# A change to a kernel

A Trainium2 kernel in raw Bass. Each change is traced through the code before it is run; then its result is given, and at the end why.

## The inputs

From the reference program:

~~~python
D_MODEL = 1024
BATCH = 1
SEQ = 512
DEPTH = 2
DEC_BATCH = 1
DEC_SEQ = 32
PAST_LEN = 256
CHUNK = 64
A_PAST_CHUNKS = 8
N_HEADS_A = 8
HEAD_DIM_A = 64
REL_MIN = -(CHUNK - 1)
REL_MAX = 2 * CHUNK
N_REL = REL_MAX - REL_MIN + 1
N_HEADS_B = 4
HEAD_K_B = 64
HEAD_V_B = 128
GATE_RANK = 16
GATE_NORM = 16.0
CONV_W = 31
D_FF = 4 * D_MODEL
N_AB_LAYERS = (DEPTH + 1) // 2
N_C_LAYERS = DEPTH // 2
EPS = 1e-6
WA = N_HEADS_A * HEAD_DIM_A
KB = N_HEADS_B * HEAD_K_B
VB = N_HEADS_B * HEAD_V_B
P_AB = 3 * WA + 2 * KB + 2 * VB + GATE_RANK
kernel_name = "chunk_band_gla_conformer_hybrid_step"
_drawn_inputs = setup_inputs
def setup_inputs(seed: int = 0) -> dict:
    key = jax.random.key(seed)
    ks = jax.random.split(key, 32)
    def nrm(k, shape, scale):
        return jax.random.normal(k, shape, jnp.float32) * scale
    la_len = min(A_PAST_CHUNKS * CHUNK, PAST_LEN)
    return {
        "x_prompt": nrm(ks[0], (BATCH, SEQ, D_MODEL), 1.0),
        "x_sample": nrm(ks[1], (DEC_BATCH, DEC_SEQ, D_MODEL), 1.0),
        "cache_a_k": nrm(ks[2], (N_AB_LAYERS, DEC_BATCH, la_len, N_HEADS_A, HEAD_DIM_A), 1.0),
        "cache_a_v": nrm(ks[3], (N_AB_LAYERS, DEC_BATCH, la_len, N_HEADS_A, HEAD_DIM_A), 1.0),
        "state_b": nrm(ks[4], (N_AB_LAYERS, DEC_BATCH, N_HEADS_B, HEAD_K_B, HEAD_V_B), 0.5),
        "cache_c": nrm(ks[5], (N_C_LAYERS, DEC_BATCH, CONV_W - 1, D_MODEL), 0.5),
        "norm_mix_g": 1.0 + nrm(ks[6], (DEPTH, D_MODEL), 0.02),
        "norm_ffn_g": 1.0 + nrm(ks[7], (DEPTH, D_MODEL), 0.02),
        "w_in_ab": nrm(ks[8], (N_AB_LAYERS, D_MODEL, P_AB), D_MODEL ** -0.5),
        "a_q_norm_g": 1.0 + nrm(ks[9], (N_AB_LAYERS, HEAD_DIM_A), 0.02),
        "a_k_norm_g": 1.0 + nrm(ks[10], (N_AB_LAYERS, HEAD_DIM_A), 0.02),
        "a_rel_bias": nrm(ks[11], (N_AB_LAYERS, N_HEADS_A, N_REL), 0.5),
        "b_gate_w_up": nrm(ks[12], (N_AB_LAYERS, GATE_RANK, KB), GATE_RANK ** -0.5),
        "b_gate_b": nrm(ks[13], (N_AB_LAYERS, KB), 0.1),
        "b_out_norm_g": 1.0 + nrm(ks[14], (N_AB_LAYERS, HEAD_V_B), 0.02),
        "w_out_ab": nrm(ks[15], (N_AB_LAYERS, D_MODEL, D_MODEL), D_MODEL ** -0.5),
        "c_w_pw1": nrm(ks[16], (N_C_LAYERS, D_MODEL, 2 * D_MODEL), D_MODEL ** -0.5),
        "c_b_pw1": nrm(ks[17], (N_C_LAYERS, 2 * D_MODEL), 0.02),
        "c_w_dw": nrm(ks[18], (N_C_LAYERS, CONV_W, D_MODEL), CONV_W ** -0.5),
        "c_b_dw": nrm(ks[19], (N_C_LAYERS, D_MODEL), 0.02),
        "c_ln_g": 1.0 + nrm(ks[20], (N_C_LAYERS, D_MODEL), 0.02),
        "c_ln_b": nrm(ks[21], (N_C_LAYERS, D_MODEL), 0.02),
        "c_w_pw2": nrm(ks[22], (N_C_LAYERS, D_MODEL, D_MODEL), D_MODEL ** -0.5),
        "c_b_pw2": nrm(ks[23], (N_C_LAYERS, D_MODEL), 0.02),
        "w_ffn_up": nrm(ks[24], (DEPTH, D_MODEL, D_FF), D_MODEL ** -0.5),
        "w_ffn_down": nrm(ks[25], (DEPTH, D_FF, D_MODEL), D_FF ** -0.5),
    }
def setup_inputs(seed=0):
    import zlib
    import numpy as np
    out = dict(_drawn_inputs(seed))
    spreads = {}
    factors = {'a_q_norm_g': 111.813,
     'b_out_norm_g': 16.531,
     'c_b_dw': 3.75,
     'c_ln_g': 141.157,
     'c_ln_b': 126.556,
     'c_b_pw2': 96.759,
     'norm_ffn_g': 5.043,
     'a_rel_bias': 4.889}
    for name, (base, spread) in spreads.items():
        noise = np.random.default_rng([zlib.crc32(name.encode()), seed]).standard_normal(out[name].shape)
        drawn = base * np.exp(spread * noise) if base else spread * noise
        out[name] = __import__('jax').numpy.asarray(drawn.astype(out[name].dtype))
    for name, factor in factors.items():
        out[name] = (out[name] * factor).astype(out[name].dtype)
    return out
~~~

## The kernel

This version passes the check below. Parts that the changes do not touch are left out, as marked.

~~~python
from contextlib import ExitStack
import concourse.bass as bass
from concourse import mybir
F32 = mybir.dt.float32
F32R = mybir.dt.float32r
ACT = mybir.ActivationFunctionType
ALU = mybir.AluOpType
AX = mybir.AxisListType
P = 128
D = 1024
KT = D // P
SEQ, DEC = 512, 32
TOK = SEQ + DEC
# ... lines 14 to 17 left out
HA, DA = 8, 64
HB, DKB, DVB = 4, 64, 128
PAST = 256
NREL = 192
RANK = 16
CONV = 31
PAD = CONV - 1
CW = SEQ + PAD + DEC + 2
PE_TAPS = 14
PAIRS = PE_TAPS // 2
LAST_PAIR = (PE_TAPS, PE_TAPS + 1)
CROSS = LAST_PAIR[1] + 1 - PAIRS
# ... lines 30 to 38 left out
X_MIX0, X_CAT, X_FFN0, X_MIX1, X_FFN1 = (8 * n for n in range(5))
V_MIX, V_FFN, V_B1, V_BDW, V_LNG, V_LNB, V_B2, V_GB, V_ON, V_QG, V_KG = 0, 16, 32, 48, 56, 64, 72, 80, 82, 83, 84
V_N = 85
# ... lines 42 to 48 left out
def hybrid_kernel(nc, x_prompt, x_sample, cache_a_k, cache_a_v, state_b, cache_c, norm_mix_g, norm_ffn_g,
# ... lines 50 to 56 left out
    def sem(name):
        return ctx.enter_context(nc.semaphore(name))
    resid = sb(ctx, "resid", [P, KT, TOK])
# ... lines 60 to 68 left out
    ident = sb(ctx, "ident", [P, P])
    ones = sb(ctx, "ones", [P, P])
# ... lines 71 to 73 left out
    vec_rows = sb(ctx, "vec_rows", [V_N, P])
    vecs = sb(ctx, "vecs", [P, V_N])
    g_qk = sb(ctx, "g_qk", [P, 8])
    eps = sb(ctx, "eps", [P, 1])
    w_dw = sb(ctx, "w_dw", [P, KT, CONV])
    dw_swap = sb(ctx, "dw_swap", [P, KT, CROSS])
    cc_T = sb(ctx, "cc_T", [P, KT, PAD])
# ... lines 81 to 88 left out
    no_use = sb(ctx, "no_use", [P, 1])
    with ExitStack() as over:
        x_h = sb(over, "x_h", [P, KT, TOK], F32R)
        x_l = sb(over, "x_l", [P, KT, TOK], F32R)
# ... lines 93 to 102 left out
    with ExitStack() as over:
        sb(over, "under_x", [P, 2, KT, TOK])
        with ExitStack() as mix:
            x_rows = sb(mix, "x_rows", [P, TT + 1, D])
            dw_rows = sb(mix, "dw_rows", [CONV, D])
            dw_cross = sb(mix, "dw_cross", [CROSS, D])
            cc_rows = sb(mix, "cc_rows", [PAD, D])
        with ExitStack() as mix:
            proj = sb(mix, "proj", [P, N_PROJ, TOK])
            lr = sb(mix, "lr", [RANK, TOK])
            with ExitStack() as part:
                qk_sq = sb(part, "qk_sq", [P, 8, TOK])
                wlr = sb(part, "wlr", [P, KT, RANK])
                wlr_h = sb(part, "wlr_h", [P, KT, P], F32R)
                wlr_l = sb(part, "wlr_l", [P, KT, P], F32R)
            with ExitStack() as part:
                bias = sb(part, "bias", [P, 4, 512])
                cv_rows = sb(part, "cv_rows", [P, 2, HA * DA])
# ... lines 121 to 135 left out
    ccn = [a[0:PAD].rearrange("p k t -> p (k t)")[:, 0:D] for a in (relu, relu2)]
# ... lines 137 to 142 left out
    last_rows = proj[0:HA, N_PROJ - 2:N_PROJ, :].rearrange("p a t -> p (a t)")
    rel, rel_u = last_rows[:, 0:NREL], last_rows[:, NREL:NREL + 640].rearrange("p (o n) -> p o n", o=1)
# ... lines 145 to 147 left out
    spare = resid[:].rearrange("p k t -> p (k t)")
    v_rows = spare[:, 0:(TT + 1) * HA * DA].rearrange("p (c n) -> p c n", n=HA * DA)
    ck_T = spare[:, 2560:2560 + 4 * PAST].rearrange("p (a t) -> p a t", t=PAST)
    resid_dram = nc.dram_tensor("resid_scratch", (P, KT * TOK), F32, kind="Internal").ap()
    ps = ctx.enter_context(nc.psum_tensor("ps", [P, 8, 512], F32))
    rel_dram = nc.dram_tensor("rel_scratch", (HA, 640), F32, kind="Internal").ap()
    def slot(m):
        return ps[:, 2 * m:2 * m + 2, 0:HALF]
    def flat(m):
        return ps[:, 2 * m:2 * m + 2, :].rearrange("p a b -> p (a b)")
# ... lines 158 to 162 left out
        return slice(c * P, c * P + (P if c < TT else DEC))
    def frames_back(c):
        return slice(TOK - frames(c).stop, TOK - frames(c).start)
    def width(c):
        return P if c < TT else DEC
    x_landed = [sem(f"x_landed{c}") for c in range(TT + 1)]
    gains_landed, rows_landed = sem("gains_landed"), sem("rows_landed")
# ... lines 170 to 176 stand in the diff
    vec_ready = sem("vec_ready")
    gemm_done = sem("gemm_done")
    slot_free = [sem("slot_free0"), sem("slot_free1")]
    sq_ready, sumsq_step, ms_ready, std_ready, rstd_ready = (sem(n) for n in (
        "sq_ready", "sumsq_step", "ms_ready", "std_ready", "rstd_ready"))
    xn_ready, xh_ready, xl_ready = sem("xn_ready"), sem("xh_ready"), sem("xl_ready")
    relu2_done, hidh_done, hidl_done = sem("relu2_done"), sem("hidh_done"), sem("hidl_done")
    wlr_hi, wlr_lo = sem("wlr_hi"), sem("wlr_lo")
    qk_sq_ready, qk_ms, qk_std, qk_norm = (sem(n) for n in ("qk_sq_ready", "qk_ms", "qk_std", "qk_norm"))
    resid_saved, resid_back = sem("resid_saved"), sem("resid_back")
    lev_ready = [sem("lev_ready0"), sem("lev_ready1")]
    rel_built, rel_stored, bias_landed, bias_ready = (sem(n) for n in (
        "rel_built", "rel_stored", "bias_landed", "bias_ready"))
    lr_done, lr_ready, gate_done, gate_abs, gate_min, gate_ln, bt_ready, eb_ready = (sem(n) for n in (
        "lr_done", "lr_ready", "gate_done", "gate_abs", "gate_min", "gate_ln", "bt_ready", "eb_ready"))
    rows_T = sem("rows_T")
    rows_out = [sem("rows_out_a"), sem("rows_out_v")]
    inverse_ready = sem("inverse_ready")
    silu_done, rows_made = sem("silu_done"), sem("rows_made")
    pair_zero, masks_ready, corners_ready = (sem(n) for n in ("pair_zero", "masks_ready", "corners_ready"))
    score_done, score_read, nmax_ready, exp_done, prob_ready, probT_done, probT_ready, o_done, o_copied = (
        sem(n) for n in ("score_done", "score_read", "nmax_ready", "exp_done", "prob_ready", "probT_done",
                         "probT_ready", "o_done", "o_copied"))
    lev_diff, lev_exp, kd_diff, kd_exp, kd_ready, kd_T, kd_rows_ready = (sem(n) for n in (
        "lev_diff", "lev_exp", "kd_diff", "kd_exp", "kd_ready", "kd_T", "kd_rows_ready"))
    pairs_done, picked, kv_done, state_ready, ob_done, ob_ready = (sem(n) for n in (
        "pairs_done", "picked", "kv_done", "state_ready", "ob_done", "ob_ready"))
    ob_sq, ob_gated, ob_ms, ob_std, ob_rstd, ob_spread, ob_cat = (sem(n) for n in (
        "ob_sq", "ob_gated", "ob_ms", "ob_std", "ob_rstd", "ob_spread", "ob_cat"))
    diag_ready, taps_done = sem("diag_ready"), sem("taps_done")
    glu_edges, conv_step, conv_ready, cvmean, cv_centred, cv_sq, cv_var, cv_std, cv_norm, cv_silu = (
        sem(n) for n in ("glu_edges", "conv_step", "conv_ready", "cvmean", "cv_centred", "cv_sq",
                         "cv_var", "cv_std", "cv_norm", "cv_silu"))
    cv_hi, cv_lo, swapped = sem("cv_hi"), sem("cv_lo"), [sem("swapped0"), sem("swapped1")]
    edges_T, edges_out = sem("edges_T"), sem("edges_out")
    y_ready, y_T, y_stage = sem("y_ready"), sem("y_T"), sem("y_stage")
    y_stored = [sem("y_stored0"), sem("y_stored1")]
    a_step, v_step, p_step = sem("a_step"), sem("v_step"), sem("p_step")
    stored = sem("stored")
    def sum_flat(n):
        return ps[:, 4 + 2 * n:6 + 2 * n, :].rearrange("p a b -> p (a b)")
    TURNS = 5 * HA // 2
# ... lines 219 to 245 left out
    CH = CW // 2
# ... lines 247 to 263 left out
    def _(sp):
# ... lines 265 to 268 left out
        def load_parameters():
            for at, n, src in ((V_B1, 16, as_rows(c_b_pw1)), (V_BDW, 8, as_rows(c_b_dw)), (V_LNG, 8, as_rows(c_ln_g)),
                               (V_LNB, 8, as_rows(c_ln_b)), (V_B2, 8, as_rows(c_b_pw2)), (V_GB, 2, as_rows(b_gate_b)),
                               (V_ON, 1, b_out_norm_g)):
                sp.dma_start(vec_rows[at:at + n, :], src).then_inc(rows_landed, 16)
            for at, src in ((V_QG, a_q_norm_g), (V_KG, a_k_norm_g)):
                for b in range(2):
                    sp.dma_start(vec_rows[at:at + 1, b * DA:(b + 1) * DA], src).then_inc(rows_landed, 16)
            sp.dma_start(wlr[:], w_view(w_in_ab[0])[:, :, N_PROJ * P:N_PROJ * P + RANK]).then_inc(rows_landed, 16)
            sp.dma_start(dw_rows[:], c_w_dw[0]).then_inc(rows_landed, 16)
            for h in range(2):
                to, of = (a.rearrange("t (k h c) -> t k h c", h=2, c=P // 2) for a in (
                    dw_cross[:], c_w_dw[0, PAIRS:PAIRS + CROSS]))
                sp.dma_start(to[:, :, h, :], of[:, :, 1 - h, :]).then_inc(rows_landed, 16)
            sp.dma_start(cc_rows[:], cache_c[0, 0]).then_inc(rows_landed, 16)
            sp.dma_start(gate_w[:], b_gate_w_up[0]).then_inc(rows_landed, 16)
            sp.dma_start(rel, a_rel_bias[0]).then_inc(rows_landed, 16)
            sp.dma_start(state_s[:], state_b[0, 0].rearrange("(a b) k v -> (b k) a v", b=2)).then_inc(rows_landed, 16)
# ... lines 287 to 296 left out
        def columns(w, at=0):
            v = w_view(w)
            return lambda n: v[:, :, bass.ds(n * 256 + at, 256)]
# ... lines 300 to 315 left out
            sp.dma_start(y_sample[0][:, k * P:(k + 1) * P], y_rows[0:DEC, k % 2, TT, :])\
                .then_inc(y_stored[k % 2], 16)
        for n in range(2):
            sp.wait_ge(y_stored[n], 32 * (KT // 2))
    @block.gpsimd
    def _(pool):
        steps = [0]
        def own(ins):
# ... lines 324 to 330 stand in the diff
        pool.memset(wlr_l[:].bitcast(F32), 0.0)
        pool.memset(mean_ha[:], 0.0)
        own(pool.memset(ident[:], 0.0))
        own(pool.affine_select(out=ident[:], in_=ident[:], compare_op=ALU.not_equal, fill=1.0, base=0,
                               pattern=[[-1, P]], channel_multiplier=1))
        own(pool.memset(mean_ha[0:DA, 0:DA], 1.0 / DA))
        pool.memset(mean_ha[DA:P, DA:P], 1.0 / DA).then_inc(consts, 1)
        pool.wait_ge(consts, 1)
# ... lines 339 to 354 left out
        own(pool.memset(masks[:], 0.0))
        for n, w in enumerate(levels()[2:]):
            second = masks[:, n, :].rearrange("p (a h c) -> p a h c", h=2, c=w)[:, :, 1, :]
            own(pool.memset(second, 1.0))
            own(pool.affine_select(out=second, in_=second, compare_op=ALU.is_ge, fill=0.0, base=0,
                                   pattern=[[-2 * w, P // (2 * w)], [0, w]], channel_multiplier=1))
            own(pool.affine_select(out=second, in_=second, compare_op=ALU.is_ge, fill=0.0, base=w - 1,
# ... lines 362 to 365 left out
        pool.wait_ge(xl_ready, KT)
        pool.dma_start(resid_dram, spare).then_inc(resid_saved, 16)
        pool.wait_ge(rel_built, 3)
        pool.dma_start(rel_dram, last_rows[:, NREL:NREL + 640]).then_inc(rel_stored, 16)
# ... lines 370 to 383 left out
        own(pool.memset(mean_row[:], 0.0))
# ... lines 385 to 412 left out
        pool.wait_ge(gemm_done, tile0(U_PW1))
        pool.memset(glu[:, :, 0:PAD], 0.0).then_inc(glu_edges, 1)
        pool.tensor_copy(glu[:, :, PAD + SEQ:PAD + SEQ + PAD], cc_T[:]).then_inc(glu_edges, 1)
        pool.memset(glu[:, :, FW - 2:FW], 0.0).then_inc(glu_edges, 1)
        pool.tensor_tensor(fold[:], ident[:, 0:P // 2], ident[:, P // 2:P], ALU.add).then_inc(glu_edges, 1)
        for m in range(KT):
            pool.wait_ge(slot_free[1], m + (tile0(U_PW1) // 2 + 1))
# ... lines 420 to 429 left out
    def _(act):
        steps = [0]
        def own(ins):
            ins.then_inc(a_step, 1)
            steps[0] += 1
            act.wait_ge(a_step, steps[0])
        for at, src in ((V_MIX, norm_mix_g), (V_FFN, norm_ffn_g)):
            act.dma_start(vec_rows[at:at + 16, :], as_rows(src)).then_inc(gains_landed, 16)
        def split_hi(u, i, d):
            s = d % 2
            act.wait_ge(w_landed[s], i * 16 + 16 * (u // 2 + d // 2 + 1))
            if not (u == 0 and isinstance(i, int) and i == 0 and d < 2):
                act.wait_ge(gemm_done, i * 2 * 2 + (tile0(u + d - 2) + 2))
            act.activation(w_h[s][:], w_raw[:, s], ACT.Copy).then_inc(w_hi, 1)
# ... lines 444 to 455 left out
        def square(n, k, parity, ready, at):
            act.wait_ge(ready, at)
# ... lines 458 to 460 left out
        def resid_tile(k):
            return resid[:, k, :] if isinstance(k, int) else \
                resid[:, bass.ds(k, 1), :].rearrange("p o t -> p (o t)")
        def hi_gain(x0, xh, k, gain, ready, at):
            act.wait_ge(ready, at)
            act.activation(xh[:, k, :] if isinstance(k, int) else
                           xh[:, bass.ds(k, 1), :].rearrange("p o t -> p (o t)"), resid_tile(k), ACT.Copy,
                           scale=vecs[:, bass.ds(k + gain, 1)]).then_inc(xh_ready, 1)
        def frame_std(n):
            act.wait_ge(ms_ready, n + 1)
            act.activation(halves(sumsq[:]), sum_ps(0), ACT.Sqrt, bias=eps[:, 0:1]).then_inc(std_ready, 1)
        act.wait_ge(consts, 1)
# ... lines 473 to 483 stand in the diff
                act.wait_ge(xn_ready, k + 1)
                act.activation(x_h[:, k, :], xn[:, k % 3, :], ACT.Copy).then_inc(xh_ready, 1)
        def square_qk(u, m):
            act.wait_ge(slot_free[m], tile0(u) // 2 + 1)
            act.activation(qk_sq[:, 2 * u + m, :], proj[:, 2 * u + m, :], ACT.Square).then_inc(qk_sq_ready, 1)
        def std_qk(t):
            act.wait_ge(qk_ms, t + 1)
            act.wait_ge(qk_norm, t + 2)
            act.activation(halves(sumsq[:]), sum_ps(t % 2), ACT.Sqrt, bias=eps[:, 0:1]).then_inc(qk_std, 1)
        def copy_rows(g):
# ... lines 494 to 497 left out
            act.activation(dst, src, ACT.Copy).then_inc(rows_out[0], 1)
        def gate_logs():
            for n in range(2):
                act.wait_ge(gate_done, n + 1)
                own(act.activation(halves(gl_a[:, n, :]), sum_ps(n), ACT.Abs, bias=vecs[:, V_GB + n:V_GB + n + 1]))
# ... lines 503 to 505 left out
        for u in range(U_ATT):
            if u == U_ATT - 1:
                for g in range(0, G_K, 2):
                    copy_rows(g)
            split_hi(0, 0, u + 1)
            if u == 0:
                frame_std(0)
            if 2 <= u < 6:
                std_qk(2 * u - 4)
                std_qk(2 * u - 3)
# ... lines 516 to 521 stand in the diff
        copy_rows(G_CK)
        def exp_scores(n):
            M, nk = width(block_of(n)), keys(n)
            act.wait_ge(nmax_ready, n + 1)
            p, b = prob[0:M, n % 4, 0:nk], n % 4
            act.activation(p, p, ACT.Exp, bias=small[0:M, 4 + b:5 + b], accum_out=small[0:M, 8 + b:9 + b])\
                .then_inc(exp_done, 1)
        def copy_probT(n):
# ... lines 530 to 534 left out
            ins = act.activation(prob_T[:, n % 2, 0:full], ps[:, 6, 0:full], ACT.Copy)
            if nk % P:
                ins = act.activation(prob_T[0:nk % P, n % 2, full:full + M], ps[0:nk % P, 6, full:full + M],
                                     ACT.Copy)
            ins.then_inc(probT_ready, 1)
        def copy_o(t):
            act.wait_ge(o_done, t + 1)
            act.activation(proj[:, T_Q + t // 5, frames_back(t % 5)], ps[:, 7, 0:width(t % 5)], ACT.Copy)\
# ... lines 543 to 575 left out
        for n in range(2):
            act.wait_ge(kd_T, n + 1)
            src = kd_bank(n)
            act.activation(kd_rows[:, 0:TT, n * P:(n + 1) * P], ps[:, src, :].rearrange("p (c f) -> p c f", f=P),
                           ACT.Copy)
            act.activation(kd_rows[0:DEC, TT, n * P:(n + 1) * P], kd_last(n), ACT.Copy)\
# ... lines 582 to 616 left out
        for k in range(KT):
# ... lines 618 to 630 left out
            act.activation(x_h[:, k, :], src, ACT.Copy).then_inc(xh_ready, 1)
        def squares_of(n, u0, gain=None):
            def evacuate(i, s):
                for m in range(2):
                    k, at = i * 4 + (2 * s + m), i * 2 + (tile0(u0 + s) // 2 + 1)
# ... lines 636 to 640 left out
        def hidden(layer, c, u0):
            base = 4 * 8 * layer + 8 * c
            def evacuate(i, s):
                for m in range(2):
                    act.wait_ge(slot_free[m], i * 2 + (tile0(u0 + s) // 2 + 1))
                    act.activation(relu2[:, m, :], relu[:, m, :], ACT.Square).then_inc(relu2_done, 1)
                    act.wait_ge(relu2_done, i * 4 + (base + 2 * s + m + 1))
                    act.activation(hid_h[c % 2][:, bass.ds(i * 4 + (2 * s + m), 1), :].rearrange("p o t -> p (o t)"),
                                   relu2[:, m, :], ACT.Copy).then_inc(hidh_done, 1)
# ... lines 650 to 661 left out
        def gate(i, s):
            m = i * 2 + s
            act.wait_ge(gemm_done, i * 4 + (tile0(U_PW1 + s) + 1))
            act.activation(halves(sig[:, s, :]), slot(0), ACT.Sigmoid,
                           bias=vecs[:, bass.ds(i * 2 + (V_B1 + 8 + s), 1)]).then_inc(slot_free[0], 1)
        def diagonals(i, s):
            m = i * 2 + s
            act.wait_ge(taps_done, m + 1)
            for pair in tap_pairs(m):
                for t, w, at in ((pair[0], w_dw, m * CONV + pair[0]), (pair[1], dw_swap, m * CROSS + (pair[1] - PAIRS))):
                    ins = act.activation(diag[:, s, t, :], fold[:], ACT.Identity,
                                         scale=w[:].rearrange("p k c -> p (k c)")[:, bass.ds(at, 1)])
# ... lines 674 to 687 left out
        act.activation(no_use[:], eps[:], ACT.Sqrt)
        def cv_deviation(c):
            act.wait_ge(cv_var, KT * (c + 1))
            act.activation(rstd[:, cv_half(c)], sum_ps(1, CH)[:, c, :], ACT.Sqrt, bias=eps[:, 0:1]).then_inc(cv_std, 1)
# ... lines 692 to 700 left out
        for j in range(2 * KT):
# ... lines 702 to 706 left out
            act.activation(xn[:, j % 3, cv_span(c)], src, ACT.Silu, scale=vecs[:, V_LNG + k:V_LNG + k + 1],
                           bias=vecs[:, V_LNB + k:V_LNB + k + 1]).then_inc(cv_silu, 1)
            act.wait_ge(cv_silu, j + 1)
            act.activation(x_h[:, k, cv_span(c)], xn[:, j % 3, cv_span(c)], ACT.Copy).then_inc(cv_hi, 1)
        phase(U_PW2, 4, squares_of(3, U_PW2, V_FFN + 8), ahead=True)
        def y_out(u):
            for i in range(2):
                for s in range(2):
                    if u + 2 * i + s + 1 < U_END:
                        split_hi(u, i, s + 1)
                    for m in range(2):
# ... lines 718 to 720 left out
                            act.wait_ge(y_stored[k % 2], 32 * (k // 2))
                        b = sum_flat(k % 2)
                        act.activation(y_rows[:, k % 2, 0:TT, :], b[:, 0:SEQ].rearrange("p (c f) -> p c f", f=P),
                                       ACT.Copy).then_inc(y_stage, 1)
                        act.activation(y_rows[0:DEC, k % 2, TT, :], b[0:DEC, 512:512 + P], ACT.Copy)\
                            .then_inc(y_stage, 1)
        act.wait_ge(stored, 16 * 8)
# ... lines 728 to 733 stand in the diff
        for k in range(KT):
            if k >= 2:
# ... lines 736 to 761 stand in the diff
            return ins
        def norm(n):
            pe.wait_ge(sumsq_step, 8 * (n + 1))
            mean_of(sum_ps(0), sumsq, mean_d).then_inc(ms_ready, 1)
        def tile(s, m, xh, xl, ready=None):
            for k in range(KT):
                if ready:
# ... lines 769 to 774 left out
            ins.then_inc(gemm_done, 1)
        def unit(u0, i, s, xh, xl, ready=None, between=None):
            pe.wait_ge(w_lo, i * 2 + (u0 + s + 1))
            for m in range(2):
                pe.wait_ge(slot_free[m], i * 2 + tile0(u0 + s) // 2)
                tile(s, m, xh, xl, ready if s == 0 and m == 0 else None)
                if between and m == 0:
                    between()
        def together(u0, s, xh, xl, ready):
            pe.wait_ge(w_lo, u0 + s + 1)
            for m in range(2):
                pe.wait_ge(slot_free[m], tile0(u0 + s) // 2)
            for k in range(KT):
                ready(k)
                for m in range(2):
                    w = slice(m * P, (m + 1) * P)
                    for q, (a, b) in enumerate(((w_h, xh), (w_h, xl), (w_l, xh))):
                        for t in range(2):
                            ins = pe.matmul(ps[:, 2 * m + t, 0:HALF], a[s][:, k, w], b[:, k, t * HALF:(t + 1) * HALF],
                                            start=(k == 0 and q == 0), stop=(k == KT - 1 and q == 2))
                    if k == KT - 1:
                        ins.then_inc(gemm_done, 1)
        def by_halves(u0, s, xh, xl, ready):
            pe.wait_ge(w_lo, u0 + s + 1)
            for m in range(2):
                pe.wait_ge(slot_free[m], tile0(u0 + s) // 2)
            for t in range(2):
                for k in range(KT):
                    ready(t, k)
                    for m in range(2):
# ... lines 805 to 808 left out
                        if t == 1 and k == KT - 1:
                            ins.then_inc(gemm_done, 1)
        def project(u0, units, xh, xl, x0=None, before=lambda i, s: None, after=lambda i, s: None, between=None):
            ready = None if x0 is None else (lambda k: pe.wait_ge(xl_ready, x0 + k + 1))
            if between:
                unit(u0, 0, 0, xh, xl, ready, between)
                unit(u0, 0, 1, xh, xl)
                ready = None
            with pe.Fori(1 if between else 0, units // 2) as i:
                for s in range(2):
# ... lines 819 to 827 stand in the diff
            mean_of(sum_ps(t % 2), qk_sq[:, t, :], mean_ha).then_inc(qk_ms, 1)
        def turn_rows(g):
            for n in range(4):
                if g < G_CK:
                    M, src = width(g % 5), proj[:, (T_V, T_K)[g // 5] + n, frames(g % 5)]
                elif g < G_VB:
                    f = 2 * (g - G_CK) + n // 2
                    M, src = P, ck_rows[:, n % 2, f * P:(f + 1) * P]
                else:
                    M, src = width(g - G_VB), proj[:, T_VB + n, frames(g - G_VB)]
                ins = pe.transpose(rows_group(g)[1][0:M, n * P:(n + 1) * P], src, ident[:])
            ins.then_inc(rows_T, 1)
        def low_rank():
            pe.wait_ge(wlr_lo, 1)
            pe.wait_ge(qk_std, 8)
            for k in range(KT):
                for q, (a, b) in enumerate(((wlr_h, x_h), (wlr_h, x_l), (wlr_l, x_h))):
# ... lines 845 to 850 left out
                if g >= 2:
                    pe.wait_ge(rows_out[g % 2], (g - 2) // 2 + 1)
                turn_rows(g)
        def gates():
            pe.wait_ge(qk_norm, 10)
            early_rows(G_K)
            pe.wait_ge(lr_ready, 1)
            pe.wait_ge(rows_out[0], 5)
# ... lines 859 to 867 stand in the diff
            unit(0, u // 2, u % 2, x_h, x_l)
        low_rank()
        pe.wait_ge(slot_free[1], tile0(6) // 2)
        early_rows(0)
        unit(0, (U_ATT - 1) // 2, 1, x_h, x_l, None, gates)
        pe.wait_ge(late_landed, 32)
        pe.wait_ge(gate_abs, 2)
# ... lines 875 to 877 left out
        def project_step(j):
# ... lines 879 to 881 left out
            if k == 0:
                pe.wait_ge(slot_free[m], tile0(u) // 2)
            for q, (a, b) in enumerate(((w_h, x_h), (w_h, x_l), (w_l, x_h))):
# ... lines 885 to 888 left out
            if k == KT - 1:
                ins.then_inc(gemm_done, 1)
        def scores(t):
# ... lines 892 to 895 left out
            for k, at, nk in parts:
                for e in range(2):
                    n, rows = 2 * t + e, slice(e * DA, (e + 1) * DA)
                    if at == 0 and n >= 2:
                        pe.wait_ge(score_read, n - 1)
                    ins = pe.matmul(ps[0:M, 4 + e, at:at + nk], proj[rows, T_Q + hp, frames_back(c)],
                                    k[rows, 0:nk], start=True, stop=True)
                    if at + nk == keys(n):
# ... lines 904 to 908 left out
        def turn(n):
# ... lines 910 to 913 left out
            for j, w in key_tiles(n):
                ins = pe.transpose(ps[0:w, 6, j * M:(j + 1) * M], prob[0:M, n % 4, j * P:j * P + w],
                                   ident[0:M, 0:M])
            ins.then_inc(probT_done, 1)
        def values(t):
# ... lines 919 to 924 left out
            for j, w in tiles:
                rows = v_rows[0:w, j, :] if c < TT else (cv_rows[:, j, :] if j < 2 else v_rows[0:w, TT, :])
                for e in range(2):
                    h = 2 * hp + e
                    ins = pe.matmul(ps[e * DA:(e + 1) * DA, 7, 0:M], rows[:, h * DA:(h + 1) * DA],
# ... lines 930 to 934 left out
        for t in range(TURNS + 2):
            steps = list(range(64 * t // TURNS, 64 * (t + 1) // TURNS)) if t < TURNS else []
            if t >= 2:
                turn(2 * t - 4)
                if t == TURNS:
                    pe.wait_ge(slot_free[0], tile0(U_OUT) // 2)
# ... lines 941 to 951 left out
            elif t > TURNS:
                pe.wait_ge(slot_free[1], tile0(U_OUT) // 2)
# ... lines 954 to 1041 left out
        def concat(k):
# ... lines 1043 to 1048 left out
            pe.wait_ge(xl_ready, X_CAT + k + 1)
# ... lines 1050 to 1072 left out
        def gated(i, d):
            s = d % 2
            pe.wait_ge(w_lo, i * 2 + (U_PW1 + d + 1))
            for m in range(2):
                pe.wait_ge(slot_free[m], i * 2 + tile0(U_PW1 + d) // 2)
                tile(s, m, x_h, x_l)
        def add_taps(i, d):
            m, s = i * 2 + d, d % 2
            pe.wait_ge(diag_ready, m + 1)
            pe.wait_ge(slot_free[1], m + (tile0(U_PW1) // 2 + 1))
# ... lines 1083 to 1086 left out
            for pair in pairs:
                for c in range(2):
                    for across in range(2):
                        for r in range(2):
                            rows, to = (slice(h * (P // 2), (h + 1) * (P // 2)) for h in (r, 1 - r if across else r))
                            tap = pair[across]
                            at = tap + c * CH
# ... lines 1094 to 1104 left out
        together(U_PW1, 0, x_h, x_l, lambda k: pe.wait_ge(xl_ready, X_MIX1 + k + 1))
# ... lines 1106 to 1115 left out
        pe.wait_ge(slot_free[0], tile0(U_PW2) // 2)
# ... lines 1117 to 1121 left out
        pe.wait_ge(slot_free[1], tile0(U_PW2) // 2)
# ... lines 1123 to 1130 left out
        for n in range(2):
            at = SEQ if n == 0 else SEQ + PAD + DEC
# ... lines 1133 to 1136 left out
        by_halves(U_PW2, 0, x_h, x_l, lambda t, k: pe.wait_ge(cv_lo, t * KT + k + 1))
# ... lines 1138 to 1141 left out
        def last_down(u, h, l):
# ... lines 1143 to 1150 left out
            for i in range(2):
                for s in range(2):
                    pe.wait_ge(w_lo, u + 2 * i + s + 1)
                    for m in range(2):
                        k = 4 * i + 2 * s + m
                        pe.wait_ge(slot_free[m], tile0(u + 2 * i + s) // 2)
# ... lines 1157 to 1162 left out
    def _(dve):
        steps = [0]
        def own(ins):
            ins.then_inc(v_step, 1)
            steps[0] += 1
            dve.wait_ge(v_step, steps[0])
# ... lines 1169 to 1173 left out
        dve.tensor_copy(vecs[:, 0:V_B1], ps[:, 4, 0:V_B1]).then_inc(gains_ready, 1)
        dve.wait_ge(gains_ready, 1)
        def split_lo(u, i, d):
            s = d % 2
            dve.wait_ge(w_hi, i * 2 + (u + d + 1))
            dve.tensor_tensor(w_l[s][:], w_raw[:, s], w_h[s][:].bitcast(F32), ALU.subtract).then_inc(w_lo, 1)
        def phase(u0, units, evacuate, first=None, ahead=None):
            if first or ahead:
                for s in range(2):
                    if s or not ahead:
                        split_lo(u0, 0, s + 1)
# ... lines 1185 to 1189 left out
            with dve.Fori(1 if first or ahead else 0, units // 2) as i:
                for s in range(2):
                    split_lo(u0, i, s + 1)
                    evacuate(i, s)
        def lo_gain(k, x0, xl, xh, gain):
            dve.wait_ge(xh_ready, k + (x0 + 1))
            r, l, h = at(resid, k), at(xl, k), at(xh, k).bitcast(F32)
            dve.scalar_tensor_tensor(out=l, in0=r, scalar=vecs[:, bass.ds(k + gain, 1)], in1=h,
                                     op0=ALU.mult, op1=ALU.subtract).then_inc(xl_ready, 1)
# ... lines 1199 to 1202 left out
        def lo(k, x0, src):
            dve.wait_ge(xh_ready, x0 + k + 1)
            dve.tensor_tensor(x_l[:, k, :], src, x_h[:, k, :].bitcast(F32), ALU.subtract).then_inc(xl_ready, 1)
        def norm(n, x0, gain):
            dve.wait_ge(std_ready, n + 1)
            own(dve.reciprocal(rstd[:, 0:TOK], sumsq[:]))
            for k in range(KT + 1):
                if k < KT:
                    if k >= 3:
                        dve.wait_ge(xl_ready, x0 + k - 2)
                    dve.scalar_tensor_tensor(out=xn[:, k % 3, :], in0=resid[:, k, :],
                                             scalar=vecs[:, gain + k:gain + k + 1], in1=rstd[:, 0:TOK],
                                             op0=ALU.mult, op1=ALU.mult).then_inc(xn_ready, 1)
                if k >= 1:
# ... lines 1217 to 1248 stand in the diff
            if u < 2:
                out = out[:, ::-1]
            if u == 6:
                dve.scalar_tensor_tensor(out=halves(out), in0=slot(m), scalar=DKB ** -0.5, in1=halves(r_tok),
                                         op0=ALU.mult, op1=ALU.mult).then_inc(slot_free[m], 1)
                return
            dve.tensor_tensor(halves(out), slot(m), halves(r_tok), ALU.mult).then_inc(slot_free[m], 1)
        def norm_qk(t):
# ... lines 1257 to 1259 left out
            dve.scalar_tensor_tensor(out=proj[:, t, :], in0=proj[:, t, :], scalar=g_qk[:, t:t + 1],
                                     in1=rstd[:, 0:TOK], op0=ALU.mult, op1=ALU.mult).then_inc(qk_norm, 1)
# ... lines 1262 to 1267 left out
        def low_rank():
            dve.wait_ge(lr_done, 1)
            dve.tensor_tensor(halves(lr[:]), ps[0:RANK, 4:6, 0:HALF], halves(r_tok)[0:RANK], ALU.mult)\
                .then_inc(lr_ready, 1)
        def gate_minima():
            for g in range(2):
                dve.wait_ge(gate_abs, g + 1)
                dve.tensor_scalar(halves(gl_b[:, g, :]), sum_ps(g), vecs[:, V_GB + g:V_GB + g + 1], 0.0, ALU.add,
                                  ALU.min).then_inc(gate_min, 1)
        for u in range(U_ATT):
# ... lines 1278 to 1281 left out
            split_lo(0, 0, u + 1)
            if u == 0:
                frame_scale(0)
            for m in range(2):
                if 2 <= u < 6:
                    norm_qk(2 * u - 4 + m)
                scaled(u, m)
                if u == U_ATT - 1 and m == 0:
# ... lines 1290 to 1295 stand in the diff
            M, nk = width(c), keys(n)
            first = 512 - nk
            dve.wait_ge(score_done, n + 1)
            if c == 0:
                dve.wait_ge(bias_ready, h + 1)
            if n >= 4:
                dve.wait_ge(probT_done, n - 3)
            b = n % 4
            dve.tensor_tensor_reduce(prob[0:M, b, 0:nk], ps[0:M, 4 + n % 2, 0:nk], bias[0:M, h % 4, first:first + nk],
                                     1.0, -3.0e38, ALU.add, ALU.max, small[0:M, b:b + 1]).then_inc(score_read, 1)
        def negated_max(n):
            M, b = width(block_of(n)), n % 4
            dve.wait_ge(score_read, n + 1)
            dve.tensor_scalar(small[0:M, 4 + b:5 + b], small[0:M, b:b + 1], -1.0, None, ALU.mult)\
# ... lines 1310 to 1314 left out
        def normalised(n):
            M, nk, b = width(block_of(n)), keys(n), n % 4
            dve.wait_ge(inverse_ready, n + 1)
            dve.tensor_scalar(prob[0:M, b, 0:nk], prob[0:M, b, 0:nk], small[0:M, 12 + b:13 + b], None, ALU.mult)\
# ... lines 1319 to 1324 left out
        def cumulated(g):
            dve.wait_ge(gate_min, g + 1)
            dve.wait_ge(gate_ln, 1)
            own(dve.tensor_tensor(gl_b[:, g, :], gl_b[:, g, :], gl_a[:, g, :], ALU.subtract))
            for c in range(TT + 1):
                dve.tensor_tensor_scan(bt[:, g, frames(c)], ones[:, 0:width(c)], gl_b[:, g, frames(c)], 0.0,
                                       ALU.mult, ALU.add).then_inc(bt_ready, 1)
        def kd_differences(g):
            for seg, w in ((slice(0, SEQ), P), (slice(SEQ, TOK), DEC)):
                b = bt[:, g, seg].rearrange("p (c t) -> p c t", t=w)
                ins = dve.tensor_tensor(kd[:, g, seg].rearrange("p (c t) -> p c t", t=w),
                                        b[:, :, w - 1:w].to_broadcast((P, (seg.stop - seg.start) // w, w)), b,
                                        ALU.subtract)
            ins.then_inc(kd_diff, 1)
        def decayed(g):
            dve.wait_ge(kd_exp, g + 1)
            dve.tensor_tensor(kd[:, g, :], kd[:, g, :], proj[:, T_KB + g, :], ALU.mult)
            dve.wait_ge(eb_ready, 1)
            dve.tensor_tensor(qe[:, g, :], proj[:, T_QB + g, :], eb[:, g, :], ALU.mult).then_inc(kd_ready, 1)
        def level_differences(g, group):
            for l in LEVELS[group]:
                w = levels()[l]
                z, b, _, _ = by_halves(g, l)
                ref = b[:, :, 0, w - 1:w].to_broadcast((P, z.shape[1], w))
                dve.tensor_tensor(z[:, :, 0, :], ref, b[:, :, 0, :], ALU.subtract)
                ins = dve.tensor_tensor(z[:, :, 1, :], b[:, :, 1, :], ref, ALU.subtract)
            ins.then_inc(lev_diff, 1)
        def level_products(g, group):
            dve.wait_ge(lev_exp, 3 * g + group + 1)
            for l in LEVELS[group]:
                z, _, k, q = by_halves(g, l)
                dve.tensor_tensor(z[:, :, 0, :], z[:, :, 0, :], k[:, :, 0, :], ALU.mult)
# ... lines 1357 to 1360 left out
        for t in range(TURNS + 2):
# ... lines 1362 to 1390 left out
            if 16 <= t < 19:
                if t == 16:
                    dve.wait_ge(gemm_done, tile0(11))
# ... lines 1394 to 1422 left out
        def new_state(m):
# ... lines 1424 to 1430 left out
            else:
                last = frames(c).stop - 1
                dve.scalar_tensor_tensor(out=st, in0=st, scalar=eb[b:b + DKB, h // 2, last:last + 1], in1=kv,
                                         op0=ALU.mult, op1=ALU.add).then_inc(state_ready, 1)
        def gated_ob(h):
# ... lines 1436 to 1438 left out
            dve.scalar_tensor_tensor(out=o, in0=o, scalar=vecs[:, V_ON:V_ON + 1], in1=proj[:, T_GB + h, :],
                                     op0=ALU.mult, op1=ALU.mult).then_inc(ob_gated, 1)
# ... lines 1441 to 1458 left out
        for h in range(HB + 1):
            if h < HB:
                dve.wait_ge(ob_spread, h + 1)
                o = halves(proj[:, T_VB + h, :])
                dve.tensor_tensor(o, sum_ps(1 - h % 2), o, ALU.mult).then_inc(ob_cat, 1)
# ... lines 1464 to 1466 left out
        def add_resid(u0, bias_at=None, x0=None, gain=None):
            def evacuate(i, s):
                for m in range(2):
                    k = i * 4 + (2 * s + m)
                    dve.wait_ge(gemm_done, i * 4 + (tile0(u0 + s) + m + 1))
                    r = halves(at(resid, k))
                    if bias_at is None:
                        dve.tensor_tensor(r, slot(m), r, ALU.add).then_inc(slot_free[m], 1)
                    else:
                        dve.scalar_tensor_tensor(out=r, in0=slot(m), scalar=vecs[:, bass.ds(k + bias_at, 1)], in1=r,
                                                 op0=ALU.add, op1=ALU.add).then_inc(slot_free[m], 1)
# ... lines 1478 to 1481 left out
        def hidden(layer, c, u0):
            base = 32 * layer + 8 * c
            def evacuate(i, s):
                for m in range(2):
                    t = i * 4 + (2 * s + m)
                    dve.wait_ge(gemm_done, i * 4 + (tile0(u0 + s) + m + 1))
                    dve.wait_ge(hidl_done, t + base + 1)
                    dve.scalar_tensor_tensor(out=halves(relu[:, m, :]), in0=slot(m), scalar=0.0, in1=halves(r_tok),
                                             op0=ALU.max, op1=ALU.mult).then_inc(slot_free[m], 1)
                    dve.wait_ge(hidh_done, t + (base + 1))
                    dve.tensor_tensor(at(hid_l[c % 2], t), relu2[:, m, :], at(hid_h[c % 2], t).bitcast(F32),
                                      ALU.subtract).then_inc(hidl_done, 1)
# ... lines 1494 to 1508 left out
        def gated_frames(i, s):
            m = i * 2 + s
            dve.wait_ge(slot_free[0], m + (tile0(U_PW1) // 2 + 1))
            dve.wait_ge(gemm_done, i * 4 + (tile0(U_PW1 + s) + 2))
# ... lines 1513 to 1520 left out
            ins.then_inc(slot_free[1], 1)
        def taps_of(m):
            return range(2 * len(tap_pairs(m)), CONV)
        def conv_taps(i, s):
            m = i * 2 + s
            dve.wait_ge(slot_free[1], m + (tile0(U_PW1) // 2 + 1))
# ... lines 1527 to 1585 left out
        for j in range(2 * KT):
            dve.wait_ge(cv_hi, j + 1)
            l, src, h = (a[:, n, cv_span(j // KT)] for a, n in ((x_l, j % KT), (xn, j % 3), (x_h, j % KT)))
            dve.tensor_tensor(l, src, h.bitcast(F32), ALU.subtract).then_inc(cv_lo, 1)
# ... lines 1590 to 1595 left out
        def edges():
            for n in range(2):
                dve.wait_ge(edges_T, n + 1)
                dve.tensor_copy(ccn[n], flat(2 + n)[0:PAD, :]).then_inc(edges_out, 1)
        phase(U_PW2, 4, add_resid(U_PW2, V_B2, X_FFN1, V_FFN + 8), ahead=edges)
        def y_out(u):
            for i in range(2):
                for s in range(2):
                    if u + 2 * i + s + 1 < U_END:
                        split_lo(u, i, s + 1)
                    for m in range(2):
                        k = 4 * i + 2 * s + m
                        dve.wait_ge(gemm_done, tile0(u + 2 * i + s) + m + 1)
# ... lines 1609 to 1613 left out
                        dve.engine_nop().then_inc(slot_free[m], 1)
# ... lines 1615 to 1644 left out
~~~

## The check

Each version is built for the chip and then run in the instruction-level simulator with its race detector on. The run must end, and the outputs must be finite and agree with the reference within bounds. A version can fail by a data race, a semaphore race, a deadlock, NaN or inf, wrong values, a read of memory that it has not written, or a refusal by the build. The simulator fills memory that was never written with NaN and refuses most reads of bytes that still belong to an earlier tile. The race detector takes semaphore waits and drains, with what follows from them, as order. Queue order serves between TensorE's matmuls and transposes, except in the row-tile case below; on another engine it does not order a compute instruction's write after an earlier compute instruction's read, whatever the distance. It also counts as data races, when nothing orders them, two engines on one PSUM bank and 32-partition quadrant, reads included; two matmuls from different row tiles of one tiling mode into one bank and quadrant; and two Pool instructions in which different Q7 cores both read or both write the same 16 partitions, the cores being counted from each operand's start partition. A wait on an engine's compute instruction covers its earlier compute instructions. Most reads of SBUF or PSUM bytes last written under another tensor's name are refused, padding included.

## Change 1, to the kernel above

~~~diff
--- before.py
+++ after.py
@@ -170,7 +170,7 @@
     late_landed = sem("late_landed")
     w_landed = [sem("w_landed0"), sem("w_landed1")]
     w_hi, w_lo = sem("w_hi"), sem("w_lo")
-    consts = sem("consts")
+    consts, ones_ready = sem("consts"), sem("ones_ready")
     gains_T, gains_ready = sem("gains_T"), sem("gains_ready")
     r_ready = sem("r_ready")
     vec_T = sem("vec_T")
@@ -324,7 +324,7 @@
             ins.then_inc(p_step, 1)
             steps[0] += 1
             pool.wait_ge(p_step, steps[0])
-        pool.memset(ones[:], 1.0)
+        pool.memset(ones[:], 1.0).then_inc(ones_ready, 1)
         pool.memset(mean_d[:], 1.0 / D)
         pool.memset(eps[:], EPS)
         pool.memset(wlr_h[:].bitcast(F32), 0.0)
@@ -473,11 +473,10 @@
         act.wait_ge(gains_ready, 1)
         for k in range(KT):
             hi_gain(0, x_h, k, V_MIX, slot_free[k % 2], k // 2 + 1)
-            if k == 3:
+            if k == 1:
                 split_hi(0, 0, 0)
             square(0, k, k % 2, slot_free[k % 2], k // 2 + 1)
-        act.wait_ge(vec_ready, 1)
-        act.activation(wlr_h[:, :, 0:RANK], wlr[:], ACT.Copy).then_inc(wlr_hi, 1)
+        act.activation(no_use[:], eps[:], ACT.Sqrt)
         def norm(n, x0):
             frame_std(n)
             for k in range(KT):
@@ -516,6 +515,9 @@
             if u < 4:
                 square_qk(u, 0)
                 square_qk(u, 1)
+            if u == 0:
+                act.wait_ge(vec_ready, 1)
+                act.activation(wlr_h[:, :, 0:RANK], wlr[:], ACT.Copy).then_inc(wlr_hi, 1)
         copy_rows(6)
         copy_rows(8)
         gate_logs()
@@ -728,6 +730,12 @@
         ffn(1, U_FFN1, y_out)
     @block.tensor
     def _(pe):
+        def keep_clock(n, bank):
+            any_bits = ones[:].bitcast(mybir.dt.bfloat16)
+            for _ in range(n):
+                pe.matmul(ps[:, bank, 0:2 * P], any_bits[:, 0:P], any_bits, start=True, stop=True)
+        pe.wait_ge(ones_ready, 1)
+        keep_clock(16, 6)
         pe.wait_ge(gains_landed, 32)
         pe.wait_ge(consts, 1)
         pe.transpose(ps[:, 4, 0:V_B1], vec_rows[0:V_B1, :], ident[0:V_B1, 0:V_B1]).then_inc(gains_T, 1)
@@ -736,26 +744,12 @@
                 pe.wait_ge(slot_free[k % 2], k // 2)
             for c in range(TT + 1):
                 if k == 0:
+                    keep_clock((0, 14, 6, 2, 2)[c], 6)
                     pe.wait_ge(x_landed[c], 16)
                 M = width(c)
                 ins = pe.transpose(flat(k % 2)[:, c * P:c * P + M], x_rows[0:M, c, k * P:(k + 1) * P],
                                    ident[0:M, 0:M])
             ins.then_inc(gemm_done, 1)
-        pe.wait_ge(rows_landed, 16 * 19)
-        pe.transpose(ps[:, 7, 0:V_N], vec_rows[:], ident[0:V_N, 0:V_N]).then_inc(vec_T, 1)
-        for k in range(KT):
-            ins = pe.transpose(ps[:, 5, k * CONV:(k + 1) * CONV], dw_rows[:, k * P:(k + 1) * P], ident[0:CONV, 0:CONV])
-        for k in range(KT):
-            at = KT * CONV + k * CROSS
-            ins = pe.transpose(ps[:, 5, at:at + CROSS], dw_cross[:, k * P:(k + 1) * P], ident[0:CROSS, 0:CROSS])
-        ins.then_inc(vec_T, 1)
-        for k in range(KT):
-            ins = pe.transpose(ps[:, 6, k * PAD:(k + 1) * PAD], cc_rows[:, k * P:(k + 1) * P], ident[0:PAD, 0:PAD])
-        ins.then_inc(vec_T, 1)
-        def keep_clock(n, bank):
-            any_bits = ones[:].bitcast(mybir.dt.bfloat16)
-            for _ in range(n):
-                pe.matmul(ps[:, bank, 0:2 * P], any_bits[:, 0:P], any_bits, start=True, stop=True)
         def mean_of(dst, src, w, n=HALF, start=True, stop=True):
             for a in range(2):
                 ins = pe.matmul(dst[:, a, :], w[:], src[:, a * n:(a + 1) * n], start=start, stop=stop)
@@ -819,9 +813,18 @@
                     before(i, s)
                     unit(u0, i, s, xh, xl, ready)
                     after(i, s)
-        def mean_square():
-            pe.wait_ge(vec_ready, 1)
-            norm(0)
+        def parameters():
+            pe.wait_ge(rows_landed, 16 * 19)
+            pe.transpose(ps[:, 7, 0:V_N], vec_rows[:], ident[0:V_N, 0:V_N]).then_inc(vec_T, 1)
+            for k in range(KT):
+                ins = pe.transpose(ps[:, 7, P + k * CONV:P + (k + 1) * CONV], dw_rows[:, k * P:(k + 1) * P], ident[0:CONV, 0:CONV])
+            for k in range(KT):
+                at = P + KT * CONV + k * CROSS
+                ins = pe.transpose(ps[:, 7, at:at + CROSS], dw_cross[:, k * P:(k + 1) * P], ident[0:CROSS, 0:CROSS])
+            ins.then_inc(vec_T, 1)
+            for k in range(KT):
+                ins = pe.transpose(ps[:, 6, k * PAD:(k + 1) * PAD], cc_rows[:, k * P:(k + 1) * P], ident[0:PAD, 0:PAD])
+            ins.then_inc(vec_T, 1)
         def qk_mean(t):
             pe.wait_ge(qk_sq_ready, t + 1)
             pe.wait_ge(qk_norm, t + 1)
@@ -859,9 +862,15 @@
             pe.wait_ge(rows_out[1], 5)
             for n in range(2):
                 mean_of(sum_ps(n), lr, gate_w[:, n * P:(n + 1) * P]).then_inc(gate_done, 1)
-        x_ready = lambda k: pe.wait_ge(xl_ready, X_MIX0 + k + 1)
-        unit(0, 0, 0, x_h, x_l, x_ready, mean_square)
+        def x_ready(k):
+            if k == KT - 1:
+                norm(0)
+            pe.wait_ge(xl_ready, X_MIX0 + k + 1)
+        together(0, 0, x_h, x_l, x_ready)
+        parameters()
         for u in range(1, U_ATT - 1):
+            if u == 2:
+                pe.wait_ge(vec_ready, 1)
             if 2 <= u < 6:
                 qk_mean(2 * u - 4)
                 qk_mean(2 * u - 3)
@@ -1217,32 +1226,31 @@
                     lo(k - 1, x0, xn[:, (k - 1) % 3, :])
         def at(tensor, t):
             return tensor[:, t, :] if isinstance(t, int) else tensor[:, bass.ds(t, 1), :].rearrange("p o t -> p (o t)")
-        for k in range(KT + 1):
-            if k < KT:
-                dve.wait_ge(gemm_done, k + 1)
-                dve.tensor_copy(resid[:, k, :], flat(k % 2)[:, 0:TOK]).then_inc(slot_free[k % 2], 1)
-            if k == 5:
-                split_lo(0, 0, 0)
-            if k:
-                dve.wait_ge(slot_free[(k - 1) % 2], (k + 1) // 2)
-                lo_gain(k - 1, X_MIX0, x_l, x_h, V_MIX)
-        dve.wait_ge(vec_T, 1)
-        own(dve.tensor_copy(vecs[:, V_B1:V_N], ps[:, 7, V_B1:V_N]))
-        for k in range(4):
-            dve.tensor_scalar(g_qk[:, k:k + 1], vecs[:, V_QG:V_QG + 1], DA ** -0.5, None, ALU.mult)
-            dve.tensor_copy(g_qk[:, 4 + k:5 + k], vecs[:, V_KG:V_KG + 1])
-        dve.wait_ge(vec_T, 2)
-        dve.tensor_copy(w_dw[:].rearrange("p k c -> p (k c)"), ps[:, 5, 0:KT * CONV])
-        dve.tensor_copy(dw_swap[:].rearrange("p k c -> p (k c)"), ps[:, 5, KT * CONV:KT * (CONV + CROSS)])
-        dve.wait_ge(vec_T, 3)
-        dve.tensor_copy(cc_T[:].rearrange("p k c -> p (k c)"), ps[:, 6, 0:KT * PAD]).then_inc(vec_ready, 1)
-        near = 384 + NREL - 1
-        dve.tensor_copy(rel_u[:, 0, 0:383], rel[:, NREL - 1:NREL].to_broadcast((HA, 383))).then_inc(rel_built, 1)
-        dve.tensor_copy(rel_u[:, 0, 383:near], rel[:, ::-1]).then_inc(rel_built, 1)
-        dve.tensor_copy(rel_u[:, 0, near:640], rel[:, 0:1].to_broadcast((HA, 640 - near))).then_inc(rel_built, 1)
-        dve.wait_ge(wlr_hi, 1)
-        dve.tensor_tensor(wlr_l[:, :, 0:RANK], wlr[:], wlr_h[:, :, 0:RANK].bitcast(F32), ALU.subtract)\
-            .then_inc(wlr_lo, 1)
+        for k in range(KT):
+            dve.wait_ge(gemm_done, k + 1)
+            dve.tensor_copy(resid[:, k, :], flat(k % 2)[:, 0:TOK]).then_inc(slot_free[k % 2], 1)
+        split_lo(0, 0, 0)
+        for k in range(KT):
+            dve.wait_ge(slot_free[k % 2], k // 2 + 1)
+            lo_gain(k, X_MIX0, x_l, x_h, V_MIX)
+        def parameters():
+            dve.wait_ge(vec_T, 2)
+            own(dve.tensor_copy(vecs[:, V_B1:V_N], ps[:, 7, V_B1:V_N]))
+            for k in range(4):
+                dve.tensor_scalar(g_qk[:, k:k + 1], vecs[:, V_QG:V_QG + 1], DA ** -0.5, None, ALU.mult)
+                dve.tensor_copy(g_qk[:, 4 + k:5 + k], vecs[:, V_KG:V_KG + 1])
+            dve.tensor_copy(w_dw[:].rearrange("p k c -> p (k c)"), ps[:, 7, P:P + KT * CONV])
+            dve.tensor_copy(dw_swap[:].rearrange("p k c -> p (k c)"), ps[:, 7, P + KT * CONV:P + KT * (CONV + CROSS)])
+            dve.wait_ge(vec_T, 3)
+            dve.tensor_copy(cc_T[:].rearrange("p k c -> p (k c)"), ps[:, 6, 0:KT * PAD]).then_inc(vec_ready, 1)
+            near = 384 + NREL - 1
+            dve.tensor_copy(rel_u[:, 0, 0:383], rel[:, NREL - 1:NREL].to_broadcast((HA, 383))).then_inc(rel_built, 1)
+            dve.tensor_copy(rel_u[:, 0, 383:near], rel[:, ::-1]).then_inc(rel_built, 1)
+            dve.tensor_copy(rel_u[:, 0, near:640], rel[:, 0:1].to_broadcast((HA, 640 - near))).then_inc(rel_built, 1)
+        def low_rank_weights():
+            dve.wait_ge(wlr_hi, 1)
+            dve.tensor_tensor(wlr_l[:, :, 0:RANK], wlr[:], wlr_h[:, :, 0:RANK].bitcast(F32), ALU.subtract)\
+                .then_inc(wlr_lo, 1)
         def scaled(u, m):
             dve.wait_ge(gemm_done, tile0(u) + m + 1)
             out = proj[:, 2 * u + m, :]
@@ -1290,6 +1298,10 @@
                     for g in (5, 7, 9):
                         copy_rows(g)
                     gate_minima()
+            if u == 0:
+                parameters()
+            if u == 1:
+                low_rank_weights()
         copy_rows(G_CK + 1)
         def biased(n):
             h, c = head(n), block_of(n)
~~~

### Trace

1. Hunks in order.
- H1: new semaphore `ones_ready`.
- H2: Pool's `memset(ones)` increments it.
- H3: ACT's `split_hi(0, 0, 0)` moves from k=3 to k=1; the `vec_ready` wait and `wlr_h` copy leave; a dummy Sqrt into `no_use` is added.
- H4: that wait and copy return at the end of ACT's u=0.
- H5: PE `keep_clock` moves to the top; 16 matmuls into bank 6.
- H6: more `keep_clock` into bank 6 at k=0; the parameter transposes leave.
- H7: PE `parameters()`: `dw_rows`, `dw_cross` go to bank 7 from column 128; `mean_square` and its `vec_ready` wait go.
- H8: `together` replaces `unit` for u=0; `norm(0)` at k=7; `parameters()` after it; `vec_ready` wait at u=2.
- H9: DVE copies all of `resid`, then `split_lo`, then `lo_gain`; `parameters()` and `low_rank_weights()` become functions.
- H10: they are called after u=0 and u=1.

2. Warm-up matmuls. `ones` [128,128] fp32 viewed as bf16 is [128,256]; the output is 256 fp32 columns, inside one bank. The read follows `pe.wait_ge(ones_ready, 1)`. No other engine touches bank 6 until DVE's `cc_T` copy, behind `vec_T >= 3`. The Trainium skill, "PSUM — Partial Sum Buffer", states that matmuls complete in program order, so the `cc_rows` transposes land after the warm-up writes. All operands start at partition 0.

3. Dummy Sqrt. `eps` is memset by Pool before the instruction that increments `consts`, and ACT has `act.wait_ge(consts, 1)`. The later write of `no_use` near line 688 follows many waits on ACT's own increments.

4. Bank 7 layout. PAIRS=7, LAST_PAIR=(14,15), CROSS=16−7=9. `vec_rows` takes columns 0..84, `dw_rows` 128..375 (8×31=248), `dw_cross` 376..447 (8×9=72); 448 ≤ 512. Does DVE read bank 7 while PE writes it? DVE's first read now waits `vec_T >= 2`, raised by the last `dw_cross` transpose. During those reads PE writes bank 6 only. Source slices in DVE match: `P:P + KT * CONV` and onward.

5. Opening progress. PE transpose k≥2 waits `slot_free[k%2] >= k//2`, raised by DVE's copies, which wait only `gemm_done >= k+1`. After eight copies both `slot_free` are 4. `split_lo(0,0,0)` waits `w_hi >= 1`, raised by ACT at k=1 after `w_landed[0] >= 16`. `lo_gain(k)` waits `xh_ready >= k+1`. `together` waits `w_lo >= 1`, `slot_free[m] >= tile0(0)//2`, the same values `unit` used. It increments `gemm_done` twice, m=0 then m=1. No cycle.

6. `norm(0)` at k=7 writes banks 4, 5 between accumulating matmuls into banks 0–3; `start` clears bits only in its own bank. DVE's gains copy from bank 4 precedes `lo_gain(0)`, whose `xl_ready` PE has waited on. The dropped `vec_ready` wait guarded bank 5, which no longer holds parameters. The producer of `sumsq_step` is left out.

7. `vec_ready` chain. PE: `parameters()` waits only `rows_landed`; DVE reaches its `parameters()` after `scaled(0, 1)`, needing `gemm_done` from `together` and `frame_scale(0)`, fed by ACT's `frame_std(0)`, which precedes ACT's new `vec_ready` wait. `split_hi(0,0,2)` for PE's u=2 comes after that wait, and DVE does not need it before `parameters()`. `square_qk(0, m)` waits on `scaled(0, m)`. No cycle. `wlr_hi` comes at the end of ACT's u=0; DVE waits on it after u=1, whose `split_lo(0,0,2)` needs `w_hi >= 3` from ACT's u=1. That also follows. `qk_mean(1)` writes banks 6, 7 at u=2, behind `pe.wait_ge(vec_ready, 1)`; that increment sits on the `cc_T` copy and covers the earlier bank 7 reads.

8. Aliasing in SBUF. In the `over` block where `under_x` comes first, `mix` scopes then open one after the other at the same base. First scope, per partition: `x_rows` 5×1024×4 = 20480 bytes at offset 0, `dw_rows` 20480..24575, `dw_cross` 24576..28671, `cc_rows` 28672..32767. Second scope: `proj` from offset 0, each tile 544×4 = 2176 bytes. Tiles 0, 1 cover 0..4351, tiles 2, 3 cover 4352..8703; tiles 0–8 end at 19584, all within `x_rows`. Tile 9 (19584..21759) is the first to reach `dw_rows`, written at u=4.

9. Do `proj` writes overtake the delayed parameter reads? `scaled(0, m)` and `scaled(1, m)` write only `x_rows` bytes, after `gemm_done` waits covering every `x_rows` transpose. Tile 9 is written by DVE after its `vec_T >= 3` wait, so PE's reads of `dw_rows`, `dw_cross`, `cc_rows` are complete. `lr`, `qk_sq`, `wlr` lie past `proj`; with T_Q, T_K, T_V, T_VB, T_GB at four tiles each, plus two each for q and k of B, N_PROJ is 24, so `proj` ends at 52224, beyond 32768. `square_qk(0, m)` therefore writes no parameter rows. `rel` sits in tile 22, written at a late unit, long after DVE's `parameters()`.

10. `wlr`, `wlr_h`, `wlr_l` share bytes with the second `part` scope (`bias`, `cv_rows`, more). `qk_sq` is 8×2176 = 17408 bytes; `bias` 8192 and `cv_rows` 4096 fall on `qk_sq`. The loads of that scope (Pool lines 370–383) are left out. They must already follow `qk_mean(7)` and `low_rank()`, and PE's `low_rank` waits `wlr_lo >= 1`, covering the moved copy and subtract. ACT's read of `wlr` is ordered after its DMA by `rows_landed` → `vec_T` → `vec_ready`. The Pool memsets of `wlr_h`, `wlr_l` precede `consts`, waited on by ACT directly and by DVE through PE's `gains_T`.

11. `g_qk` and `vecs` readers. `norm_qk` first runs at u=2 on DVE and reads `g_qk` written in `parameters()`. A same-engine read needs a wait: lines 1257–1259 and 1278–1281 are left out, but `split_lo(0,0,2)` waits `w_hi >= 3`, from ACT after its `vec_ready` wait, which covers the `g_qk` writes. `gate_logs` and later `vecs` readers on ACT follow the same wait. `hi_gain` reads `vecs[:, 0:8]`, disjoint from the columns from `V_B1`=32.

12. `rel_built` still gets 3 increments; Pool waits for 3 after `xl_ready >= KT`, only later. `rel` is read after `vec_T`, hence after `rows_landed`. `resid` is later overwritten as `v_rows`, `ck_T` under `resid_saved`, unchanged. `vec_T` waits at 2 and 3 are met by single-engine increments in order.

13. `w_h[0]` is rewritten by `split_hi(0,0,2)`, waiting `gemm_done >= tile0(0)+2`, the last matmul of `together`. In `together`, bank pair 0–1 is read by `scaled(0,0)` while m=1's last matmuls write banks 2–3. `sumsq` is rewritten by `frame_std(0)` after `ms_ready`, raised by the matmul that read it.

14. Weighing. No printed line leaves an access unordered or a wait unmet. The riskiest new access is PE's late read of `dw_rows`, `dw_cross`, `cc_rows`, whose bytes `proj` tiles 9–15 reuse; `dve.wait_ge(vec_T, 3)` ahead of those `scaled` writes closes it. The forecast is a pass, with residual risk in left-out waits.

Verdict before the run: it passes the check (chance of passing: 77 in 100).

### Result

The version passed the check. It also gave the right result on a Trainium2 chip.

## Why change 1 passed

A near version failed with a data race:

~~~text
PsumBankConflict: PSUM bank conflict (core 0): DVE READ(ps) and the earlier PE WRITE(ps) both use PSUM bank 7, partitions 0-31, and nothing orders them: the earlier instruction is PE instruction #196 and engine DVE is only synchronized with PE instructions through #180.
Prior Instruction I-3258 :  PE Matmult out=[dt.float32@ps_set+4023:[[4096, 128], [1, 9]]] in=[dt.float32@ident_set:[[128, 9], [1, 9]], dt.float32@dw_cross_set+896:[[1024, 9], [1, 128]]] start_tensor_calc=True stop_tensor_calc=True is_transpose=True tile_size=(32, 128) tile_position=(0, 0)  update:S[vec_T]++1
[cut]
~~~

From that version to this one:

~~~diff
--- before.py
+++ after.py
@@ -1235,10 +1235,9 @@
             lo_gain(k, X_MIX0, x_l, x_h, V_MIX)
         def parameters():
-            dve.wait_ge(vec_T, 1)
+            dve.wait_ge(vec_T, 2)
             own(dve.tensor_copy(vecs[:, V_B1:V_N], ps[:, 7, V_B1:V_N]))
             for k in range(4):
                 dve.tensor_scalar(g_qk[:, k:k + 1], vecs[:, V_QG:V_QG + 1], DA ** -0.5, None, ALU.mult)
                 dve.tensor_copy(g_qk[:, 4 + k:5 + k], vecs[:, V_KG:V_KG + 1])
-            dve.wait_ge(vec_T, 2)
             dve.tensor_copy(w_dw[:].rearrange("p k c -> p (k c)"), ps[:, 7, P:P + KT * CONV])
             dve.tensor_copy(dw_swap[:].rearrange("p k c -> p (k c)"), ps[:, 7, P + KT * CONV:P + KT * (CONV + CROSS)])
~~~

The change moves the `dw_rows` and `dw_cross` transposes from bank 5 into bank 7. They now fill columns 128..447, beside `vec_rows` in columns 0..84. The rule comes from the Trainium skill, "PSUM — Partial Sum Buffer": two engines on one bank and quadrant collide even on disjoint columns. The message applies the same rule.

The line that keeps it right is `dve.wait_ge(vec_T, 2)` ahead of `dve.tensor_copy(vecs[:, V_B1:V_N], ps[:, 7, V_B1:V_N])`. The second increment of `vec_T` sits on the last `dw_cross` transpose, and matmuls complete in program order. Bank 7 is next written at u=2, behind `pe.wait_ge(vec_ready, 1)`.

The near version kept `dve.wait_ge(vec_T, 1)`. That wait was enough in the original kernel only because those transposes went to bank 5. In the message, offset 4023 = 7×512 + 439, and 439 = 128 + 248 + 7×9. The input `dw_cross_set+896` gives k=7. So I-3258 is the last `dw_cross` transpose. DVE was ordered through #180 only, and #196 − #180 = 16, the eight plus eight transposes after `vec_rows`. The reader is cut from the message. In the near version the `vecs` copy is the only DVE read of `ps` between the waits at 1 and at 2. No chip run of the near version is shown (not run).

The trace in hindsight. Step 4 decided it: it laid out bank 7 and closed DVE's first read with `vec_T >= 2`. One phrase there is false: "PE writes bank 6 only". PE can also run unit u=1 into banks 0–3 during those reads; it does not write bank 7 until u=2, behind `vec_ready`. Step 14 ranked the `proj` reuse as riskiest, while the near version broke at bank 7. Steps 6 and 7 took the banks of `sum_ps` from the printed `sum_flat`. Step 10 guessed that the left-out loads "must already follow" `low_rank()`. Its claim that `wlr`, `wlr_h` and `wlr_l` share bytes with the second `part` scope is not shown either: the printed `bias` and `cv_rows` cover only 12288 bytes, all on `qk_sq`. The pass shows that no race or deadlock arises at those places or at the unseen `sumsq_step` producer; it does not show the left-out lines.

To carry over. When a change packs several TensorE outputs into one PSUM bank and quadrant, check that another engine's first read there waits on an increment that covers the last write, or that each later write waits for the reads before it. Otherwise a wait on the write of its own columns is not enough.
